# A change to a kernel

A Trainium2 kernel in raw Bass. Each change is traced through the code before it is run; then its result is given, and at the end why.

## The inputs

From the reference program:

~~~python
D_MODEL = 1024
BATCH = 1
SEQ = 256
DEPTH = 1
SSM_GROUP = 16
SSM_STATE = 64
SSM_WIDTH = D_MODEL // 2
SSM_GROUPS = SSM_WIDTH // SSM_GROUP
HEAD_DIM = 64
N_HEADS = D_MODEL // HEAD_DIM
N_KV = N_HEADS // 4
HPG = N_HEADS // N_KV
ATTN_WIDTH = N_HEADS * HEAD_DIM
KV_WIDTH = N_KV * HEAD_DIM
CMP_BLOCK = 32
CMP_STRIDE = 16
CMP_HIDDEN = 4 * HEAD_DIM
SLC_BLOCK = 64
SLC_TOPK = 16
WINDOW = 512
Q_CHUNK = 64
FORCED_SCORE = 1e4
IN_WIDTH = ATTN_WIDTH + 6 * KV_WIDTH + 3 * N_HEADS + SSM_WIDTH + 2 * D_MODEL
N_GROUPS = 4
EXP_PER_GROUP = 8
N_EXPERTS = N_GROUPS * EXP_PER_GROUP
TOPK_IN_GROUP = 2
D_EXPERT = D_MODEL // 4
MOE_BLOCK = 128
EPS = 1e-6
NEG = -1e30
GRID_W = 64
CTX_LEN = 256
NA_HEADS = 8
NA_WIN_R = 8
NA_WIN_C = 16
GQA_HEADS = 8
GQA_KV_HEADS = 2
Q_BLOCK = 128
ROPE_THETA = 10000.0
N_EXPERTS_2 = 32
TOP_K = 4
D_FF = D_MODEL
SWIGLU_LIMIT = 7.0
SWIGLU_ALPHA = 1.702
EXPERT_BLOCK = 128
NORM_EPS = 1e-6
NA_WIDTH = NA_HEADS * HEAD_DIM
IN_COLS = sum(IN_SPLITS)
def setup_inputs(seed=0):
    out = dict(first_inputs(seed))
    for name, value in second_inputs(seed + 1).items():
        if name != "x":
            out[name + "_2"] = value
    return out
def setup_inputs(seed=0):
    import zlib
    import numpy as np
    out = dict(_drawn_inputs(seed))
    spreads = {}
    factors = {'ada_b': 2.86,
     'norm1_g': 8.0,
     'ssm_lam_re': 8.0,
     'ssm_lam_im': 3.211,
     'ssm_log_dt': 3.302,
     'ssm_b_re': 4.525,
     'ssm_b_im': 6.224,
     'ssm_c_re': 5.281,
     'ssm_c_im': 4.282,
     'nsa_cmp_pos': 8.0,
     'norm2_g': 2.701,
     'moe_b_group': 8.0,
     'moe_b_expert': 7.041,
     'g_pre_mix_2': 2.766,
     'g_post_ffn_2': 4.008,
     'rpb_2': 4.691,
     'g_qnorm_2': 4.212,
     'g_knorm_2': 6.384,
     'b_router_2': 3.074,
     'b_gu_2': 8.0,
     'b_dn_2': 8.0}
    for name, (base, spread) in spreads.items():
        noise = np.random.default_rng([zlib.crc32(name.encode()), seed]).standard_normal(out[name].shape)
        drawn = base * np.exp(spread * noise) if base else spread * noise
        out[name] = __import__('jax').numpy.asarray(drawn.astype(out[name].dtype))
    for name, factor in factors.items():
        out[name] = (out[name] * factor).astype(out[name].dtype)
    return out
~~~

## The kernel

This version passes the check below. Parts that the changes do not touch are left out, as marked.

~~~python
from contextlib import ExitStack
import numpy as np
# ... lines 3 to 8 stand in the diff
AX = mybir.AxisListType
P = 128
T = 256
D = 1024
KD = D // P
TT = T // P
HD = 64
NCMP = 15
# ... lines 17 to 27 left out
CONST = {}
def constants():
    p = np.arange(P)
    parts = {}
    parts["ident"] = np.eye(P)
    parts["ones"] = np.ones((P, P))
    parts["causal"] = np.where(p[None, :] > p[:, None], NEG, 0.0)
    t = (np.arange(TT)[None, :] * P + p[:, None])
    end = np.arange(NCMP) * 16 + 31
    parts["cmpmask"] = np.where(end[None, None, :] <= t[:, :, None], 0.0, NEG).reshape(P, -1)
# ... lines 38 to 42 left out
    parts["time"] = np.broadcast_to(np.arange(T)[None, :], (P, T))
# ... lines 44 to 55 left out
    at, cols = 0, []
# ... lines 57 to 66 left out
    def mark(self, sem, key):
        name = self.names[id(sem)]
        assert (name, key) not in self.values, (name, key)
        self.n[name] = self.values[name, key] = self.n.get(name, 0) + 1
        return 1
    def nth(self, sem, key):
        return 1 if self.known is None else self.known[self.names[id(sem)], key]
def program(nc, A, const, out, known):
    counts = Counts(known)
    mark, nth = counts.mark, counts.nth
    with ExitStack() as ctx:
# ... lines 78 to 86 left out
        def cst(name, a=None, b=None):
            at, n = CONST[name]
            return K[:, at + (a or 0):at + (n if b is None else b)]
        ring = sb("ring", [P, RING, SLOT])
        xT = sb("xT", [P, KD, T])
        hT = sb("hT", [P, KD, 2 * T])
# ... lines 93 to 107 left out
        ps = ctx.enter_context(nc.psum_tensor("ps", [P, 8, 512], F32))
# ... lines 109 to 117 left out
        class Lay:
            def __init__(self, at=0):
                self.at = at
            def __call__(self, *shape):
                v = carve(self.at, *shape)
                self.at += int(np.prod(shape))
                return v
        L = Lay()
        qT = L(KD, T)
        kslc = L(4, T)
        kwin = L(4, T)
        vslc = L(TT, 256)
        vwin = L(TT, 256)
        gates = L(TT, 48)
        uT = L(4, T)
        kcT = L(60)
        vcN = L(4, HD)
        s_at = L.at
        kcmp = hN[:, 0, :].rearrange("p (g t) -> p g t", t=T)
        vcmp = hN[:, 1, :].rearrange("p (g t) -> p g t", t=T)
        bbT = L(2, 4, P)
        cT = L(2, 4, P)
        yT = L(4, T)
        fr = [L(T), L(T)]
        tabs = [L(2, T), L(2, T)]
        sa = L(2, T)
        sb_ = L(2, T)
        sw = L(2, T)
        sz = L(2, T)
        ss2 = [L(2, T), L(2, T)]
        hid = L(TT, P)
        small = L(24, 16)
        assert L.at <= ARENA, L.at
# ... lines 151 to 156 stand in the diff
        bR = carve(2048, 2, 256)
        bbuf = carve(2560, 2, 256)
        LA = Lay(s_at)
        Eb = [LA(1024), LA(1024)]
        PT = [LA(1024), LA(1024)]
        sgl = LA(2, 2, T)
        mgd = hN[:, :, :].rearrange("p a b -> p (a b)").rearrange("p (k t) -> p k t", t=T)
        yS = LA(4, T)
        oT = LA(KD, T)
# ... lines 166 to 176 left out
        at2 = L2.at
# ... lines 178 to 186 left out
        M = Lay()
# ... lines 188 to 196 left out
        glu = M(512)
# ... lines 198 to 218 left out
        def chunk(key, src, *shape):
            chunks.append((key, src, shape))
        def mod_chunk(g, k):
            w = A["ada_w" if g < 3 else "w_mod_2"][k * P:(k + 1) * P, (g % 3) * 2048:(g % 3 + 1) * 2048]
            chunk(("mod", g, k), w.rearrange("p (m c) -> p m c", c=512), 4, 512)
# ... lines 224 to 228 left out
        IN1 = [("u", 0, 2608), ("u", 1, 2864)] + [("q", c, c * 256) for c in range(4)] + \
              [("kcmp", 0, 1024), ("vcmp", 0, 1280), ("kslc", 0, 1536), ("kwin", 0, 2048),
               ("vslc", 0, 1792), ("vwin", 0, 2304)]
        for i, (n, c, at) in enumerate(IN1):
            chunk((n, c), wcols("w_in", at, at + 256), KD, 256)
            if i >= 1:
                mod_chunks(2 * i - 2, 2)
        chunk(("ng", 0), wcols("w_in", 2560, 2608), KD, 48)
        mod_chunks(22, 2)
        for kv in range(2):
            w = A["nsa_cmp_w1"][kv].rearrange("(c p) h -> p c h", p=P)
# ... lines 240 to 249 stand in the diff
        for c in range(4):
            chunk(("wo", c), wcols("w_out", c * 256, c * 256 + 256), KD, 256)
        n_front1 = len(chunks)
        moe1_at = n_front1
# ... lines 254 to 257 left out
        for n, c, at in IN2:
            chunk((n + "2", c), wcols("w_in_2", at, at + 256), KD, 256)
        for c in range(4):
            chunk(("ga2", c), wcols("w_in_2", 2304 + c * 256, 2560 + c * 256), KD, 256)
            chunk(("gb2", c), wcols("w_in_2", 3328 + c * 256, 3584 + c * 256), KD, 256)
            if c % 2 == 0:
                for x in "ab":
                    chunk(("oo" + x, c // 2), A["w_out_" + x + "_2"][:, c * 256:c * 256 + 512].rearrange("(k p) c -> p k c", p=P), 4, 512)
        for c in range(4):
            chunk(("w_o2", c), wcols("w_o_2", c * 256, c * 256 + 256), KD, 256)
        moe2_at = front2_at + len(chunks) - n1
        index = {}
        for i, (key, _, _) in enumerate(chunks):
# ... lines 271 to 276 left out
        def weights(eng, key):
            i = index[key]
            eng.wait_ge(full[i % RING], 16 * (i // RING + 1))
            return slot_ap(i, chunks[i if i < n1 else i - front2_at + n1][2])
# ... lines 281 to 289 left out
        xin = sem("x_in")
        filled = signal("psum_filled")
        emptied = signal("psum_emptied")
        vemptied = signal("psum_emptied_by_vector")
        madeV = signal("made_by_vector")
        madeA = signal("made_by_scalar")
# ... lines 296 to 299 left out
        S = {(n, kind): {x: sem(f"moe{n}_{kind}_{x}") for x in STEPS} for n in (1, 2) for kind in ("first", "more")}
# ... lines 301 to 315 left out
        def mm(*a, start, stop, **k):
            ins = nc.tensor.matmul(*a, start=start, stop=stop, **k)
            if pending[0] and start and not stop:
                ins.then_inc(freed, pending[0])
                pending[0] = 0
            return ins
# ... lines 322 to 347 left out
        for n, k in enumerate(("ssm_c_re", "ssm_c_im")):
            src = A[k].rearrange("g h p -> (g h) p").rearrange("(t q) p -> q t p", q=P)
            dst = cR[:, n, :].rearrange("p (t s c) -> p t s c", t=4, s=2)
# ... lines 351 to 363 left out
        def _(sp):
            sp.dma_start(K[:, :], const[:, :]).then_inc(xin, 16)
            sp.dma_start(hN[:, :, :], A["x"].rearrange("(a p) d -> p a d", p=P)).then_inc(xin, 16)
# ... lines 367 to 370 left out
            def load_moe1(group, wait):
# ... lines 372 to 382 left out
            for i in range(n1, len(chunks)):
                key, src, shape = chunks[i]
                at = index[key]
# ... lines 386 to 388 left out
                else:
                    sp.wait_ge(freed, n1 + at - RING - front2_at + 1)
                sp.dma_start(slot_ap(at, shape), src).then_inc(full[at % RING], 16)
# ... lines 392 to 416 left out
        def _(g):
            for dst, src in smalls:
                g.dma_start(dst, src).then_inc(tables_in, 16)
            g.wait_ge(madeA, nth(madeA, "cols"))
            for kv in range(2):
                g.wait_ge(emptied, nth(emptied, ("p1", 6 + kv)))
# ... lines 423 to 446 left out
        def _(pe):
            ident = cst("ident")
# ... lines 449 to 453 left out
            pe.wait_ge(xin, 32)
# ... lines 455 to 469 left out
            def modulation(g, k):
                w = weights(pe, ("mod", g, k))
                if k == 0 and g >= 1:
                    pe.wait_ge(emptied, nth(emptied, ("mod rows", g - 1)))
# ... lines 474 to 481 left out
            def turn_modulation(g):
                pe.wait_ge(emptied, nth(emptied, ("mod rows", g)))
                if g >= 1:
                    pe.wait_ge(vemptied if g == 1 else emptied, nth(vemptied if g == 1 else emptied, ("mod columns", g - 1)))
# ... lines 486 to 503 left out
            def take_bank():
                b = turn[0] % 2
                g = turn[0]
                if g >= 2:
                    pe.wait_ge(emptied, nth(emptied, ("p1", g - 2)))
# ... lines 509 to 527 left out
            def ssm_in(j):
                if j >= 2:
                    pe.wait_ge(vemptied, nth(vemptied, ("bu", j - 2)))
                elif j == 0:
                    pe.wait_ge(emptied, nth(emptied, "cT"))
# ... lines 533 to 552 left out
            def freeing(n=1):
                pending[0] += n
# ... lines 555 to 585 left out
            pe.wait_ge(emptied, nth(emptied, ("p1", turn[0] - 1)))
# ... lines 587 to 593 left out
            freeing(4)
# ... lines 595 to 606 left out
            for g in range(4):
                for m in range(2):
                    last = mm(ps[0:NCMP, 1, g * HD:(g + 1) * HD], hid[:, m, 64 + g * NCMP:64 + (g + 1) * NCMP], w2c[:, 1, m, :],
# ... lines 610 to 615 left out
            def seg(n, u):
                if n == 1:
                    g, tt, a = u
                    return (4, 16 if a == "cmp" else P * (tt + 1))
                return (2, 512)
            def scores(n, i, u):
                b = 2 * (i % 2)
                if i >= 2:
                    pe.wait_ge(madeA, nth(madeA, ("exp", n, i - 2)))
# ... lines 625 to 643 stand in the diff
                        q = (qaT if a == "na" else qbT)[64 * s:64 * s + 64, hp, tt * P:(tt + 1) * P]
                        kk = kaT[64 * s:64 * s + 64, hp, :] if a == "na" else kbT[64 * s:64 * s + 64, hp // 2, :]
                        o = ps[:, b + s, :]
                        last = mm(o, q, kk, start=True, stop=True)
                        if a == "na":
                            last = mm(o[:, 0:T], cst("mirror"), nab2[:, 2 * hp + s, :], start=False, stop=True, skip_group_check=True)
                last.then_inc(filled, mark(filled, ("S", n, i)))
            def turned(n, i, u):
# ... lines 652 to 655 left out
                ns, nk = seg(n, u)
                if nk == 16:
                    for s in range(ns):
                        last = nc.tensor.transpose(ps[0:NCMP, 4, s * P:(s + 1) * P], E_[:, s * 16:s * 16 + NCMP], ident)
                else:
                    for kb in range(nk // P):
                        for s in range(ns):
                            x = kb * ns + s
                            last = transpose(ps[:, 4 + x // 4, (x % 4) * P:(x % 4 + 1) * P], E_[:, s * nk + kb * P:s * nk + (kb + 1) * P])
                last.then_inc(filled, mark(filled, ("T", n, i)))
            def values(n, i, u):
                pe.wait_ge(madeA, nth(madeA, ("PT", n, i)))
                ns, nk = seg(n, u)
                pt = (PT if n == 1 else PT2)[i % 2].rearrange("p (k s q) -> p k s q", s=ns, q=P)
                if n == 1:
# ... lines 671 to 683 stand in the diff
                else:
                    a, hp, tt = u
                    if i >= 2:
                        pe.wait_ge(emptied, nth(emptied, ("O", n, i - 2)))
                    for par in range(2):
                        o = ps[64 * par:64 * par + 64, 6 + i % 2, 0:P]
                        for kb in range(4):
                            h = 2 * hp + par
# ... lines 692 to 697 stand in the diff
                turned(n, 0, units[0])
                for i, u in enumerate(units):
                    if i + 2 < len(units):
# ... lines 701 to 706 stand in the diff
            pe.wait_ge(madeA, nth(madeA, "kc"))
            pe.wait_ge(madeV, nth(madeV, "yD"))
            pe.wait_ge(emptied, nth(emptied, ("mod columns", 5)))
            attention(1, units1)
            w = weights(pe, ("glu", 0))
            for m in range(4):
                for k in range(4):
                    last = mm(ps[:, m // 2, (m % 2) * T:(m % 2 + 1) * T], w[:, k, m * P:(m + 1) * P], yS[:, k, :],
                              start=k == 0, stop=k == 3)
            last.then_inc(filled, mark(filled, "z"))
            freeing()
# ... lines 718 to 754 stand in the diff
                freeing()
            def moe_front(n, wr, nr, rbias):
                key = f"f{n}"
                sumsq(key, 0, hT[:, :, T:2 * T])
                pe.wait_ge(madeV, nth(madeV, "h" + key))
                for tt in range(TT):
                    for k in range(KD):
                        mm(ps[:, 5, tt * 64:tt * 64 + nr], hT[:, k, tt * P:(tt + 1) * P], wr[:, k, :], start=k == 0, stop=False)
                    last = mm(ps[:, 5, tt * 64:tt * 64 + nr], ones[0:1, :], rbias, start=False, stop=True)
                last.then_inc(filled, mark(filled, "logits" + key))
                for tt in range(TT):
                    for k in range(KD):
                        last = transpose(ps[:, 1 + tt * 2 + k // 4, (k % 4) * P:(k % 4 + 1) * P], hT[:, k, tt * P:(tt + 1) * P])
                last.then_inc(filled, mark(filled, "hN" + key))
                pe.wait_ge(madeV, nth(madeV, "chosen" + key))
                for tt in range(TT):
                    mm(ps[:, 5, 128 + tt * E:128 + (tt + 1) * E], cst("before"), Am[:, tt, :], start=True, stop=tt == 0)
# ... lines 772 to 959 left out
            def bank2():
                g = turn2[0]
                if g >= 4:
                    pe.wait_ge(emptied, nth(emptied, ("p2", g - 4)))
# ... lines 964 to 1008 left out
            pe.wait_ge(emptied, nth(emptied, "kbT"))
            pe.wait_ge(emptied, nth(emptied, ("p2", turn2[0] - 1)))
            pe.wait_ge(madeV, nth(madeV, ("bias", 0)))
            attention(2, units2)
            pe.wait_ge(emptied, nth(emptied, ("O", 2, len(units2) - 1)))
            for c in range(4):
# ... lines 1015 to 1025 left out
                for n in range(2):
                    for m in range(2):
                        mc = (c % 2) * 2 + m
# ... lines 1029 to 1056 left out
        def _(act_):
            a = nc.scalar.activation
            for dst, src in vectors:
                act_.dma_start(dst, src).then_inc(small_in, 16)
            def copy(dst, src, scale=1.0):
                return a(dst, src, ACT.Copy, scale=scale)
            def sqrt(key, dst):
                act_.wait_ge(madeV, nth(madeV, ("var", key)))
                a(dst, dst, ACT.Sqrt).then_inc(madeA, mark(madeA, ("std", key)))
            def square(key, src):
                a(hT[:, :, T:2 * T], src, ACT.Square).then_inc(madeA, mark(madeA, ("sq", key)))
# ... lines 1068 to 1077 left out
            act_.drain()
# ... lines 1079 to 1081 left out
            act_.drain()
            a(csil[:, :], cols[:, 0, 104:128], ACT.Sigmoid).then_inc(madeA, mark(madeA, "cols"))
# ... lines 1084 to 1089 left out
            def mod_rows(g):
                act_.wait_ge(filled, nth(filled, ("mod rows", g)))
                copy(mod_row.rearrange("p a b -> p (a b)"), ps[:, 3, :]).then_inc(emptied, mark(emptied, ("mod rows", g)))
            def mod_columns(g):
# ... lines 1094 to 1100 left out
                last.then_inc(emptied, mark(emptied, ("mod columns", g)))
# ... lines 1102 to 1115 left out
            def ssm_matrices():
# ... lines 1117 to 1119 left out
                last.then_inc(emptied, mark(emptied, "bbT"))
# ... lines 1121 to 1123 left out
                last.then_inc(emptied, mark(emptied, "cT"))
            turn = [0]
            nsin = [0]
            def take(fn):
                g = turn[0]
                act_.wait_ge(filled, nth(filled, ("p1", g)))
                fn(ps[:, g % 2, :]).then_inc(emptied, mark(emptied, ("p1", g)))
                turn[0] += 1
            def sines():
# ... lines 1133 to 1140 left out
                act_.drain()
# ... lines 1142 to 1144 left out
            for i, (n, c, _) in enumerate(IN1):
                if n in ("u", "q"):
                    dst = (uT if n == "u" else qT)[:, 2 * c:2 * c + 2, :]
                    take(lambda b: copy(dst, two(b), 0.125 if n == "q" else 1.0))
                elif n in ("kslc", "kwin"):
                    dst = kslc if n == "kslc" else kwin
# ... lines 1151 to 1181 left out
            copy(hid.rearrange("p a b -> p (a b)"), ps[:, 1, 0:256]).then_inc(madeA, mark(madeA, "hid"))
# ... lines 1183 to 1186 left out
            copy(vcN[0:NCMP, :, :].rearrange("p a b -> p (a b)"), ps[0:NCMP, 1, 0:256]).then_inc(madeA, mark(madeA, "kc"))
# ... lines 1188 to 1193 left out
            def seg(n, u):
                if n == 1:
                    g, tt, x = u
                    return (4, 16 if x == "cmp" else P * (tt + 1))
                return (2, 512)
            def exp(n, i, u):
# ... lines 1200 to 1202 left out
                ns, nk = seg(n, u)
                e_ = (Eb if n == 1 else E2)[i % 2]
                m = NCMP if nk == 16 else nk
                for s in range(ns):
                    bank, at = (2 * (i % 2) + s // 2, (s % 2) * nk) if n == 1 else (2 * (i % 2) + s, 0)
                    last = a(e_[:, s * nk:s * nk + m], ps[:, bank, at:at + m], ACT.Exp,
                             bias=stat[:, i % 2, s:s + 1], accum_out=stat[:, i % 2, 4 + s:5 + s])
                last.then_inc(madeA, mark(madeA, ("exp", n, i)))
            def turned(n, i, u):
                act_.wait_ge(filled, nth(filled, ("T", n, i)))
                ns, nk = seg(n, u)
                pt = (PT if n == 1 else PT2)[i % 2]
                if nk == 16:
                    last = copy(pt[0:NCMP, 0:4 * P], ps[0:NCMP, 4, :])
                else:
                    w = ns * nk
                    last = copy(pt[:, 0:w], ps[:, 4:6, :].rearrange("p a b -> p (a b)")[:, 0:w])
                last.then_inc(madeA, mark(madeA, ("PT", n, i)))
            def outs(n, i, u):
                if n == 1:
# ... lines 1223 to 1225 left out
                    act_.wait_ge(filled, nth(filled, ("O", n, i)))
                    last = copy(oT[:, 2 * g:2 * g + 2, tt * P:(tt + 1) * P], ps[:, 6, 0:2 * P].rearrange("p (a b) -> p a b", a=2))
                else:
                    x, hp, tt = u
# ... lines 1230 to 1235 stand in the diff
                turned(n, 0, units[0])
# ... lines 1237 to 1242 stand in the diff
            def sigmoids(key, c, prev):
                act_.wait_ge(filled, nth(filled, (key, c)))
                if c >= 1:
                    act_.wait_ge(madeV, nth(madeV, (prev, c - 1)))
                for n in range(2):
                    last = a(sgl[:, n, :, :].rearrange("p a b -> p (a b)"), ps[:, 2 + n, :], ACT.Sigmoid)
                last.then_inc(madeA, mark(madeA, ("sgl", key, c)))
            def moe_front(key, do_square=True):
# ... lines 1251 to 1255 left out
                for tt in range(TT):
                    for q in range(2):
                        if key == "f1":
                            last = copy(hN[:, tt, :].rearrange("t (k p) -> t k p", p=P)[:, :, q * 64:(q + 1) * 64],
                                        ps[:, 1 + tt * 2 + q, :].rearrange("t (p k) -> t k p", k=KD))
                        else:
                            last = copy(hN[:, tt, q * 512:(q + 1) * 512], ps[:, 1 + tt * 2 + q, :])
# ... lines 1263 to 1269 left out
            def moe(n):
                s, x = S[n, "first"], S[n, "more"]
                w = 512 if n == 2 else 256
                def block_of(s, q, onehotT):
                    act_.wait_ge(s["glu"], q)
                    a(sg[:, 0:w], glu[:, 0:w], ACT.Sigmoid, scale=1.702 if n == 2 else 1.0).then_inc(s["sig"], 1)
                    act_.wait_ge(s["turned"], q)
                    copy(actT.rearrange("p a b -> p (a b)")[:, 0:w], ps[:, 3, 0:w]).then_inc(s["actT"], 1)
                    act_.wait_ge(s["spreadT"], q)
                    copy(onehotT, ps[:, 3, T:2 * T] if n == 1 else ps[:, 1, 0:T]).then_inc(s["spread"], 1)
                run_experts(act_, n, lambda it, u, e, q, b: block_of(x, q + 1, ohtM),
                            lambda it, u, e: block_of(s, e + 1, ohtF[u % 2]))
# ... lines 1282 to 1291 stand in the diff
            square("fin", xT[:, :, :])
            sqrt("fin", rstd[:, 0:T])
            act_.wait_ge(madeV, nth(madeV, "x2"))
            square("n2", xT[:, :, :])
            sqrt("n2", rstd[:, 0:T])
            act_.wait_ge(filled, nth(filled, "ctx"))
            for tt in range(TT):
                for q in range(2):
                    last = copy(hT[:, 4 * q:4 * q + 4, T + tt * P:T + (tt + 1) * P], ps[:, 1 + tt * 2 + q, :].rearrange("p (k t) -> p k t", t=P))
            act_.drain()
            a(mgd, hT[:, :, T:2 * T], ACT.Square).then_inc(madeA, mark(madeA, ("sq", "ctx")))
            sqrt("ctx", rstd[:, T:2 * T])
            turn2 = [0]
            def take2(fn):
                g = turn2[0]
                act_.wait_ge(filled, nth(filled, ("p2", g)))
                fn(ps[:, g % 4, :]).then_inc(emptied, mark(emptied, ("p2", g)))
                turn2[0] += 1
            for h in range(2):
                def kv_b(b):
                    copy(kbN[:, 2 * h:2 * h + 2, :], two(b)[:, :, 0:P])
                    return copy(vbN[:, 2 * h:2 * h + 2, :], two(b)[:, :, P:2 * P])
                take2(kv_b)
            for c in range(2):
                take2(lambda b: copy(qbN[:, :, c * 256:(c + 1) * 256], two(b)))
            sqrt("heads", rn[:, 0:24])
            for m in range(4):
                take2(lambda b: copy(kaT[:, m, :], b))
            for c in range(2):
                for h in range(2):
                    take2(lambda b: copy(vN[:, 2 * h:2 * h + 2, c * 256:(c + 1) * 256], two(b)))
            for c in range(2):
                take2(lambda b: copy(qaT[:, 2 * c:2 * c + 2, :], two(b), 0.125))
            act_.wait_ge(filled, nth(filled, "qbT"))
            for n in range(2):
                last = copy(qbT[:, 2 * n:2 * n + 2, :], two(ps[:, 4 + n, :]), 0.125)
# ... lines 1328 to 1331 left out
            copy(kbT[0:64, 1, :], ps[0:64, 7, :]).then_inc(emptied, mark(emptied, "kbT"))
# ... lines 1333 to 1335 left out
            for c in range(4):
                act_.wait_ge(filled, nth(filled, ("y2", c)))
                copy(o2[:, 2 * c:2 * c + 2, :], two(ps[:, 4 + c, :]))
                last = a(hT[:, 2 * c:2 * c + 2, T:2 * T], two(ps[:, 4 + c, :]), ACT.Square)
# ... lines 1340 to 1344 left out
            for c in range(4):
                copy(o2[:, 2 * c:2 * c + 2, :], two(ps[:, 4 + c, :]))
                last = a(hT[:, 2 * c:2 * c + 2, T:2 * T], two(ps[:, 4 + c, :]), ACT.Square)
# ... lines 1348 to 1350 left out
            for tt in range(TT):
                for q in range(2):
                    last = copy(hN[:, tt, q * 512:(q + 1) * 512], ps[:, 1 + tt * 2 + q, :])
            last.then_inc(madeA, mark(madeA, "out"))
        @block.vector
        def _(v):
            V = nc.vector
            tt_, ts, stt = V.tensor_tensor, V.tensor_scalar, V.scalar_tensor_tensor
            def B(x, n):
                return x[:, :, None].broadcast_to([P, x.shape[1], n])
            def over(x, n):
                return x[:, None, :].broadcast_to([P, n, x.shape[1]])
            def rms(key, bank, dst, n=D):
                v.wait_ge(filled, nth(filled, ("ss", key)))
                ts(dst, ps[:, bank, 0:T], 1.0 / n, EPS, ALU.mult, ALU.add).then_inc(madeV, mark(madeV, ("var", key)))
                v.wait_ge(madeA, nth(madeA, ("std", key)))
                V.reciprocal(dst, dst)
                v.drain()
            def modulate(dst, src, r, gs, sh, key):
                for k in range(KD):
                    last = stt(dst[:, k, :], src[:, k, :], gs[:, k:k + 1], r, ALU.mult, ALU.mult)
                if sh is not None:
                    v.drain()
                    for k in range(KD):
# ... lines 1375 to 1380 stand in the diff
            v.wait_ge(madeA, nth(madeA, "cols"))
            tt_(csil[:, :], csil[:, :], cols[:, 0, 104:128], ALU.mult)
            v.drain()
            V.tensor_copy(cpad[:, :, 0:3], csil.rearrange("p (r k) -> p k r", k=KD)).then_inc(madeV, mark(madeV, "csil"))
            rms("n1", 5, rstd[:, 0:T])
            tt_(hT[:, :, 0:T], xT[:, :, :], over(rstd[:, 0:T], KD), ALU.mult)
# ... lines 1387 to 1389 left out
            def step(ins):
                v.drain()
# ... lines 1392 to 1419 left out
            v.drain()
            stt(gain[:, 0, :], mod1[:, 8:16], 1.0, cols[:, 0, 48:56], ALU.add, ALU.mult).then_inc(madeV, mark(madeV, "gain1"))
            v.drain()
# ... lines 1423 to 1443 left out
            def fraction(j):
# ... lines 1445 to 1449 left out
                stt(f, cst("time"), th, f, ALU.mult, ALU.subtract).then_inc(madeV, mark(madeV, ("fr", j)))
            fraction(0)
            fraction(1)
            for j in range(16):
# ... lines 1454 to 1463 left out
                v.drain()
# ... lines 1465 to 1488 left out
            def maxima(n, i, u):
                v.wait_ge(filled, nth(filled, ("S", n, i)))
                ns, nk = seg(n, u)
                sc = ps[:, 2 * (i % 2):2 * (i % 2) + 2, 0:ns * nk // 2].rearrange("p a (s k) -> p a s k", k=nk)
                m = NCMP if nk == 16 else nk
                dst = stat[:, i % 2, 0:ns].rearrange("p (a s) -> p a s", a=2)
                V.tensor_reduce(dst, sc[:, :, :, 0:m], AX.X, ALU.max, negate=True).then_inc(madeV, mark(madeV, ("mx", n, i)))
            def normalise(n, i, u):
                v.wait_ge(madeA, nth(madeA, ("exp", n, i)))
                ns, nk = seg(n, u)
# ... lines 1499 to 1501 left out
                if n == 1:
                    g, tt, x = u
                    at = ("cmp", "slc", "win").index(x) * 16 + 4 * g
                    c2 = c.rearrange("p (par half) -> p par half", par=2)
                    step(tt_(c2, c2, gates[:, tt, at:at + 4].rearrange("p (half par) -> p par half", par=2), ALU.mult))
                    if x == "cmp":
                        step(ts(c, c, cst("cmprow", tt, tt + 1), None, ALU.mult))
                e_ = view((Eb if n == 1 else E2)[i % 2], ns, nk)
                m = NCMP if nk == 16 else nk
                tt_(e_, e_, B(c, m), ALU.mult).then_inc(madeV, mark(madeV, ("P", n, i)))
            def bias(tt):
                v.wait_ge(bias_in[tt], 256)
                x = nab2[:, :, :].rearrange("p h (r c) -> p (h r) c", c=64)
                tt_(x, x, over(cst("namask"), 32), ALU.add).then_inc(madeV, mark(madeV, ("bias", tt)))
            def attention(n, units):
                maxima(n, 0, units[0])
                maxima(n, 1, units[1])
                normalise(n, 0, units[0])
                for i, u in enumerate(units):
                    if i + 1 < len(units):
                        normalise(n, i + 1, units[i + 1])
                    if n == 2 and i == 6:
                        bias(1)
                    if i + 2 < len(units):
                        maxima(n, i + 2, units[i + 2])
            v.wait_ge(emptied, nth(emptied, ("p1", 12)))
            attention(1, units1)
            def merge(key, gkey, out_key):
                for c in range(4):
                    v.wait_ge(madeA, nth(madeA, ("sgl", gkey, c)))
                    v.wait_ge(filled, nth(filled, (key, c)))
                    for n in range(2):
                        s_ = sgl[:, n, :, :].rearrange("p a b -> p (a b)")
                        tt_(s_, ps[:, n, :], s_, ALU.mult)
# ... lines 1536 to 1548 stand in the diff
                    k = 2 * c + m
                    last = stt(xT[:, k, :], ps[:, 4 + c, m * T:(m + 1) * T], mod1[:, 16 + k:17 + k], xT[:, k, :], ALU.mult, ALU.add)
            last.then_inc(madeV, mark(madeV, "xf1"))
            def top(scores, n, kth, chosen, a1, a2):
                x = a1[:, 0:n * n].rearrange("p (i j) -> p i j", j=n)
                y = a2[:, 0:n * n].rearrange("p (i j) -> p i j", j=n)
                mine, other = B(scores, n), over(scores, n)
                idx = cst("time", 0, n)
# ... lines 1557 to 1563 left out
            def top_experts(scores, kth, chosen, tt):
# ... lines 1565 to 1571 left out
                step(V.tensor_tensor_scan(cum, cst("ones", 0, E), eq, 0.0, ALU.mult, ALU.add))
# ... lines 1573 to 1575 left out
            def moe_front(key, gs, sh, nr):
                rms(key, 0, rstd[:, 0:T])
                modulate(hT[:, :, 0:T], xT[:, :, :], rstd[:, 0:T], gs, sh, "h" + key)
# ... lines 1579 to 1637 left out
            def moe(n):
# ... lines 1639 to 1663 left out
                def xs_out(s, dst):
                    V.tensor_copy(dst.rearrange("p a b -> p (a b)"), ps[:, 0, :]).then_inc(s["xs"], 1)
# ... lines 1666 to 1669 left out
                def ys_out(s, dst, dst1):
# ... lines 1671 to 1673 left out
                    else:
                        V.tensor_copy(dst, ps[:, 3, :]).then_inc(s["ys"], 1)
                def select(dst, e):
                    V.tensor_copy(dst, cst("ident")[:, bass.ds(e, 1)].broadcast_to([P, SLOTS[2]]))
                def units(s, q):
                    v.wait_ge(s["hidden"], q)
                    if n == 1:
                        V.tensor_copy(glu[:, 0:w], ps[:, 1, 0:w]).then_inc(s["glu"], 1)
                        v.drain()
                        tt_(lin[:, 0:w], ps[:, 1, w:2 * w], glu[:, 0:w], ALU.mult)
                    else:
                        ts(glu, ps[:, 1, :], 7.0, None, ALU.min).then_inc(s["glu"], 1)
                        ts(lin, ps[:, 2, :], 7.0, -7.0, ALU.min, ALU.max)
                        v.drain()
                        stt(lin, lin, 1.0, glu, ALU.add, ALU.mult)
                    v.drain()
# ... lines 1690 to 1735 left out
            v.drain()
# ... lines 1737 to 1740 left out
            v.wait_ge(emptied, nth(emptied, ("p2", 3)))
# ... lines 1742 to 1754 left out
            for x, x1, x2, nh in ((qbN, qt1, qt2, 8), (kbN, kt1, qt2, 2)):
                for tt in range(TT):
# ... lines 1757 to 1763 left out
                    v.drain()
# ... lines 1765 to 1802 left out
        A = {name: nc.dram_tensor(f"in_{name}_dram", shape, F32, kind="ExternalInput").ap()
             for name, shape in shapes.items()}
# ... lines 1805 to 1809 left out
~~~

## The check

Each version is built for the chip and then run in the instruction-level simulator with its race detector on. The run must end, and the outputs must be finite and agree with the reference within bounds. A version can fail by a data race, a semaphore race, a deadlock, NaN or inf, wrong values, a read of memory that it has not written, or a refusal by the build. The simulator fills memory that was never written with NaN and refuses most reads of bytes that still belong to an earlier tile.

## Change 1, to the kernel above

~~~diff
--- before.py
+++ after.py
@@ -3,6 +3,7 @@
 import concourse.bass as bass
 from concourse import mybir
 F32 = mybir.dt.float32
+BF16 = mybir.dt.bfloat16
 I32 = mybir.dt.int32
 ALU = mybir.AluOpType
 ACT = mybir.ActivationFunctionType
@@ -151,6 +152,8 @@
         cpad = L(KD, 32)
         hidR = L(256)
         mod_row = L(4, P)
+        low = L(144).bitcast(BF16)
+        ident16, causal16, cmpmask16 = low[:, 0:P], low[:, P:2 * P], low[:, 2 * P:2 * P + TT * NCMP]
         blocks = [[hT[:, 4 * kv + c // 4, T + (c % 4) * 64:T + (c % 4 + 1) * 64] for c in range(16)] for kv in range(2)]
         bd = carve(0, 2, 4 * P)
         cR = carve(1024, 2, 4 * P)
@@ -240,10 +243,11 @@
             for c in range(2):
                 chunk(("cw1", kv, c), w[:, 8 * c:8 * c + 8, :], 8, 256)
         mod_chunks(24, 16)
-        chunk(("glu", 0), A["ssm_w_glu"].rearrange("(k p) c -> p k c", p=P), 4, 512)
         for c in range(4):
             chunk(("mga", c), wcols("w_in", 3120 + c * 256, 3376 + c * 256), KD, 256)
             chunk(("mgs", c), wcols("w_in", 4144 + c * 256, 4400 + c * 256), KD, 256)
+        chunk(("glu", 0), A["ssm_w_glu"].rearrange("(k p) c -> p k c", p=P), 4, 512)
+        for c in range(4):
             chunk(("no", c), wcols("nsa_w_o", c * 256, c * 256 + 256), KD, 256)
             if c % 2 == 0:
                 chunk(("so", c // 2), A["ssm_w_o"][:, c * 256:c * 256 + 512].rearrange("(k p) c -> p k c", p=P), 4, 512)
@@ -625,19 +629,23 @@
                 if n == 1:
                     g, tt, a = u
                     nk = seg(1, u)[1]
-                    for s in range(4):
-                        par, half = s // 2, s % 2
-                        hb = 64 * par
-                        q = qT[hb:hb + 64, 2 * g + half, tt * P:(tt + 1) * P]
-                        o = ps[:, b + par, half * nk:(half + 1) * nk]
-                        if a == "cmp":
-                            o = o[:, 0:NCMP]
-                            mm(o, q, kcT[hb:hb + 64, g * NCMP:(g + 1) * NCMP], start=True, stop=False)
-                            last = mm(o, ident, cst("cmpmask", tt * NCMP, (tt + 1) * NCMP), start=False, stop=True)
-                        else:
-                            kk = (kslc if a == "slc" else kwin)[hb:hb + 64, g, 0:nk]
-                            mm(o, q, kk, start=True, stop=True)
-                            last = mm(o[:, nk - P:nk], ident, cst("causal"), start=False, stop=True, skip_group_check=True)
+                    if a == "cmp":
+                        mask, at, w = cmpmask16[:, tt * NCMP:(tt + 1) * NCMP], 0, NCMP
+                    else:
+                        mask, at, w = causal16, nk - P, P
+                    for par in range(2):
+                        o = ps[:, b + par, 0:2 * nk].rearrange("p (h k) -> p h k", h=2)[:, :, at:at + w]
+                        mm(o, ident16, mask[:, None, :].broadcast_to([P, 2, w]), start=True, stop=False, skip_group_check=True)
+                    for half in range(2):
+                        for par in range(2):
+                            hb = 64 * par
+                            q = qT[hb:hb + 64, 2 * g + half, tt * P:(tt + 1) * P]
+                            o = ps[:, b + par, half * nk:(half + 1) * nk]
+                            if a == "cmp":
+                                kk = kcT[hb:hb + 64, g * NCMP:(g + 1) * NCMP]
+                            else:
+                                kk = (kslc if a == "slc" else kwin)[hb:hb + 64, g, 0:nk]
+                            last = mm(o[:, 0:NCMP] if a == "cmp" else o, q, kk, start=False, stop=half == 1, skip_group_check=True)
                 else:
                     a, hp, tt = u
                     for s in range(2):
@@ -671,13 +679,13 @@
                     g, tt, a = u
                     if a == "cmp" and i >= 3:
                         pe.wait_ge(emptied, nth(emptied, ("O", n, i - 1)))
-                    for par in range(2):
-                        o = ps[64 * par:64 * par + 64, 6, 0:2 * P]
-                        if a == "cmp":
-                            last = mm(o, vcN[0:NCMP, g, :], pt[0:NCMP, 0, 2 * par:2 * par + 2, :], start=True, stop=False, skip_group_check=True)
-                        else:
-                            v = vslc if a == "slc" else vwin
-                            for kb in range(nk // P):
+                    for kb in range(1 if a == "cmp" else nk // P):
+                        for par in range(2):
+                            o = ps[64 * par:64 * par + 64, 6, 0:2 * P]
+                            if a == "cmp":
+                                last = mm(o, vcN[0:NCMP, g, :], pt[0:NCMP, 0, 2 * par:2 * par + 2, :], start=True, stop=False, skip_group_check=True)
+                            else:
+                                v = vslc if a == "slc" else vwin
                                 last = mm(o, v[:, kb, g * HD:(g + 1) * HD], pt[:, kb, 2 * par:2 * par + 2, :], start=False,
                                           stop=a == "win" and kb == nk // P - 1, skip_group_check=True)
                     last.then_inc(filled, mark(filled, ("O", n, i)))
@@ -692,6 +700,21 @@
                             v = vN[:, kb, h * HD:(h + 1) * HD] if a == "na" else vbN[:, kb, (hp // 2) * HD:(hp // 2 + 1) * HD]
                             last = mm(o, v, pt[:, kb, par, :], start=kb == 0, stop=kb == 3)
                     last.then_inc(filled, mark(filled, ("O", n, i)))
+            gate_at = [0, None]
+            def gate_products(n):
+                for i in range(gate_at[0], gate_at[0] + n):
+                    group, k = i // KD, i % KD
+                    c, x, m = group // 4, group // 2 % 2, group % 2
+                    if i % (2 * KD) == 0:
+                        gate_at[1] = weights(pe, (("mga", "mgs")[x], c))
+                    if k == 0 and group >= 2:
+                        pe.wait_ge(emptied, nth(emptied, ("gate", group - 2)))
+                    last = mm(ps[:, 7, m * T:(m + 1) * T], gate_at[1][:, k, m * P:(m + 1) * P], hT[:, k, 0:T], start=k == 0, stop=k == KD - 1)
+                    if k == KD - 1:
+                        last.then_inc(filled, mark(filled, ("gate", group)))
+                        if m == 1:
+                            freeing()
+                gate_at[0] += n
             def attention(n, units):
                 scores(n, 0, units[0])
                 scores(n, 1, units[1])
@@ -701,6 +724,8 @@
                         if n == 2 and units[i + 2] == ("na", 0, 1):
                             pe.wait_ge(madeV, nth(madeV, ("bias", 1)))
                         scores(n, i + 2, units[i + 2])
+                    if n == 1:
+                        gate_products(128 * (i + 1) // len(units) - 128 * i // len(units))
                     if i + 1 < len(units):
                         turned(n, i + 1, units[i + 1])
                     values(n, i, u)
@@ -718,37 +743,32 @@
             pe.wait_ge(emptied, nth(emptied, ("O", 1, len(units1) - 1)))
             so = None
             for c in range(4):
-                if c >= 1:
-                    pe.wait_ge(madeV, nth(madeV, ("mgd", c - 1)))
+                b = 2 * ((c + 1) % 2)
+                if c >= 2:
+                    pe.wait_ge(madeV, nth(madeV, ("mgd", c - 2)))
                 if c % 2 == 0:
                     so = weights(pe, ("so", c // 2))
-                for n, key in enumerate(("mga", "mgs")):
-                    w = weights(pe, (key, c))
-                    for m in range(2):
-                        for k in range(KD):
-                            last = mm(ps[:, 2 + n, m * T:(m + 1) * T], w[:, k, m * P:(m + 1) * P], hT[:, k, 0:T],
-                                      start=k == 0, stop=k == KD - 1)
-                last.then_inc(filled, mark(filled, ("gates", c)))
-                if c == 0:
-                    pe.wait_ge(madeV, nth(madeV, "yS"))
                 w = weights(pe, ("no", c))
                 for m in range(2):
                     for k in range(KD):
-                        last = mm(ps[:, 0, m * T:(m + 1) * T], w[:, k, m * P:(m + 1) * P], oT[:, k, :],
+                        last = mm(ps[:, b, m * T:(m + 1) * T], w[:, k, m * P:(m + 1) * P], oT[:, k, :],
                                   start=k == 0, stop=k == KD - 1)
+                if c == 0:
+                    pe.wait_ge(madeV, nth(madeV, "yS"))
                 for m in range(2):
                     mc = (c % 2) * 2 + m
                     for k in range(4):
-                        last = mm(ps[:, 1, m * T:(m + 1) * T], so[:, k, mc * P:(mc + 1) * P], yS[:, k, :],
+                        last = mm(ps[:, b + 1, m * T:(m + 1) * T], so[:, k, mc * P:(mc + 1) * P], yS[:, k, :],
                                   start=k == 0, stop=k == 3)
                 last.then_inc(filled, mark(filled, ("branch", c)))
-                freeing(3 if c % 2 == 0 else 4)
+                freeing(1 if c % 2 == 0 else 2)
+            pe.wait_ge(madeV, nth(madeV, ("mgd", 2)))
             for c in range(4):
-                if c == 0:
-                    pe.wait_ge(madeV, nth(madeV, ("mgd", 3)))
                 w = weights(pe, ("wo", c))
                 for m in range(2):
                     for k in range(KD):
+                        if c == 0 and m == 0 and k == 6:
+                            pe.wait_ge(madeV, nth(madeV, ("mgd", 3)))
                         last = mm(ps[:, 4 + c, m * T:(m + 1) * T], w[:, k, m * P:(m + 1) * P], mgd[:, k, :],
                                   start=k == 0, stop=k == KD - 1)
                 last.then_inc(filled, mark(filled, ("tm", c)))
@@ -1230,6 +1250,16 @@
                     act_.wait_ge(filled, nth(filled, ("O", n, i)))
                     last = copy(o2[:, (0 if x == "na" else 4) + hp, tt * P:(tt + 1) * P], ps[:, 6 + i % 2, 0:P])
                 last.then_inc(emptied, mark(emptied, ("O", n, i)))
+            gate_at = [0]
+            def gate_products(n):
+                for i in range(gate_at[0], gate_at[0] + n):
+                    group, k = i // KD, i % KD
+                    if k == KD - 1:
+                        c, x, m = group // 4, group // 2 % 2, group % 2
+                        act_.wait_ge(filled, nth(filled, ("gate", group)))
+                        dst = mgd[:, 2 * c + m, :] if x == 0 else hT[:, 2 * c + m, T:2 * T]
+                        copy(dst, ps[:, 7, m * T:(m + 1) * T]).then_inc(emptied, mark(emptied, ("gate", group)))
+                gate_at[0] += n
             def attention(n, units):
                 exp(n, 0, units[0])
                 exp(n, 1, units[1])
@@ -1237,6 +1267,8 @@
                 for i, u in enumerate(units):
                     if i + 2 < len(units):
                         exp(n, i + 2, units[i + 2])
+                    if n == 1:
+                        gate_products(128 * (i + 1) // len(units) - 128 * i // len(units))
                     if i + 1 < len(units):
                         turned(n, i + 1, units[i + 1])
                     outs(n, i, u)
@@ -1282,10 +1314,10 @@
             attention(1, units1)
             act_.wait_ge(filled, nth(filled, "z"))
             for m in range(2):
-                last = a(mgd[:, 2 * m:2 * m + 2, :].rearrange("p a b -> p (a b)"), ps[:, m, :], ACT.Sigmoid)
+                last = a(sgl[:, m, :, :].rearrange("p a b -> p (a b)"), ps[:, m, :], ACT.Sigmoid)
             last.then_inc(madeA, mark(madeA, "ysig"))
-            for c in range(4):
-                sigmoids("gates", c, "mgd")
+            a(mgd[:, :, :], mgd[:, :, :], ACT.Sigmoid)
+            a(hT[:, :, T:2 * T], hT[:, :, T:2 * T], ACT.Sigmoid).then_inc(madeA, mark(madeA, "sgl"))
             moe_front("f1")
             moe(1)
             act_.wait_ge(madeV, nth(madeV, "moe1 out"))
@@ -1375,6 +1407,10 @@
                         last = ts(dst[:, k, :], dst[:, k, :], sh[:, k:k + 1], None, ALU.add)
                 last.then_inc(madeV, mark(madeV, key))
             V.memset(cpad, 0.0)
+            v.wait_ge(xin, 32)
+            V.tensor_copy(ident16, cst("ident"))
+            V.tensor_copy(causal16, cst("causal"))
+            V.tensor_copy(cmpmask16, cst("cmpmask"))
             v.wait_ge(small_in, SMALL)
             V.tensor_copy(packs[32:48, 2, :].rearrange("p (s c) -> p s c", s=2),
                                      dt2[32:48, :, None].broadcast_to([16, 2, 64])).then_inc(madeV, mark(madeV, "dt rows"))
@@ -1536,13 +1572,21 @@
                     v.drain()
                     tt_(mgd[:, 2 * c:2 * c + 2, :], sgl[:, 0, :, :], sgl[:, 1, :, :], ALU.add).then_inc(madeV, mark(madeV, (out_key, c)))
             v.wait_ge(madeA, nth(madeA, "ysig"))
-            tt_(yS, yS, mgd[:, 0:4, :], ALU.mult).then_inc(madeV, mark(madeV, "yS"))
+            tt_(yS, yS, sgl.rearrange("p a b c -> p (a b) c"), ALU.mult).then_inc(madeV, mark(madeV, "yS"))
             tt_(mod1[:, 16:48], mod1[:, 16:48], cols[:, 0, 16:48], ALU.add)
             tt_(mod2[:, :, :], mod2[:, :, :], B(cols[:, 1, 0:48], 2), ALU.add)
             v.drain()
             stt(gain[:, 1, :], mod1[:, 32:40], 1.0, cols[:, 0, 56:64], ALU.add, ALU.mult)
             v.drain()
-            merge("branch", "gates", "mgd")
+            v.wait_ge(madeA, nth(madeA, "sgl"))
+            for c in range(4):
+                v.wait_ge(filled, nth(filled, ("branch", c)))
+                b = 2 * ((c + 1) % 2)
+                for n, x in ((0, mgd[:, 2 * c:2 * c + 2, :]), (1, hT[:, 2 * c:2 * c + 2, T:2 * T])):
+                    tt_(x, ps[:, b + n, :].rearrange("p (m t) -> p m t", t=T), x, ALU.mult)
+                v.drain()
+                x = mgd[:, 2 * c:2 * c + 2, :]
+                tt_(x, x, hT[:, 2 * c:2 * c + 2, T:2 * T], ALU.add).then_inc(madeV, mark(madeV, ("mgd", c)))
             for c in range(4):
                 v.wait_ge(filled, nth(filled, ("tm", c)))
                 for m in range(2):
~~~

### Trace

**Step 1. Hunks in order.**
- BF16 is defined. `low = L(144).bitcast(BF16)` adds arena space, with views `ident16`, `causal16` and `cmpmask16`.
- The `glu` chunk moves behind the eight `mga`/`mgs` chunks.
- `scores`, n == 1: the mask product comes first in bf16, then q·k with start=False, in banks b and b+1.
- `values`: the `par` and `kb` loops are swapped, in bank 6.
- PE `gate_products`: 128 matmuls into bank 7, spread over attention 1, with `filled`/`emptied` keys ("gate", group).
- PE merge: branches alternate banks 2,3 and 0,1. `freeing` becomes 1 or 2, and the ("mgd", c-2) waits are new.
- ACT `gate_products`: copies bank 7 halves to `mgd` or `hT[..., T:2T]`.
- ACT after attention: z sigmoids go to `sgl`, then sigmoids run in place on `mgd` and `hT[..., T:2T]`.
- V: three casting copies after `xin` 32. `yS` uses `sgl`, and the merge multiplies into `mgd` and `hT`.

**Step 2. Space and bytes of `low`.** 144 fp32 words are 288 bf16 elements. The views need 128 + 128 + 2·15 = 286, which fits. From zero, L counts 6556 up to `s_at`, then 8320 through `small`, then 256 + 256 + 512, so `low` spans 16024 to 16168. ARENA is not printed. Does the attention overlay cover `low`? The printed LA items total 1024·4 + 1024 + 1024 + 2048 = 8192 from 6556, ending at 14748. That is below 16024. Other overlays are left out.

**Step 3. Mask written before its read.** V waits `xin` 32, then writes the views, then increments later `madeV` keys. PE waits for "yD" on `madeV` before `attention(1, units1)`. That closes the order.

**Step 4. Mask-first accumulation.** Take slc, nk = 256: the view selects columns 128..255 and 384..511 of bank b. start=True clears the bank's written bits and sets them for those columns only. The later q·k with start=False adds there and overwrites at 0..127 and 256..383, as the Trainium skill's PSUM page states for clear bits. For cmp, columns 0..14 and 16..30 are masked and added. Both operands of the mask matmul are bf16 and the output is fp32. -1e30 is within bf16 range. Could two row tiles meet in one bank? par 0 (rows 0-63) writes only b and par 1 (rows 64-127) writes only b+1, so no.

**Step 5. `values` swap.** par selects the output partitions 0-63 or 64-127, in different quadrants. Bits are per quadrant, so interleaving the two sums is harmless. cmp still opens with start=True for each par.

**Step 6. Ring accounting.** Chunk order is mga0, mgs0 ... mgs3, glu, no0, so0, no1, no2, so1, no3. PE takes them in the same order. The gates free one at each m == 1 (8 in all), glu one, then 1, 2, 1, 2. The sum is 15, equal to the chunk count. `pending` lands on the next matmul with start and not stop, and both mask and gate k == 0 qualify. No wait needs a chunk still pending unless RING is tiny, and RING is not printed.

**Step 7. Can PE and ACT deadlock?** units1 has 4·2·3 = 24 units if every (g, tt, branch) is present. Call 0 does 5 steps, call 1 does steps 5..9, and call 23 does 122..127. PE's wait for group - 2 names a copy that ACT makes in the same or an earlier call, and its own filled signal comes earlier still. ACT's order of exp, gate, turned, outs mirrors PE's. No cycle appears.

**Step 8. Bank 7 between PE and ACT.** In call 1, step 7 ends group 0 (`k == KD - 1`), which increments `filled`. ACT then runs `copy(dst, ps[:, 7, m * T:(m + 1) * T])` on columns 0..255. Step 8 starts group 1 at once with `mm(ps[:, 7, m * T:(m + 1) * T], ...)` on columns 256..511. What holds it back? `if k == 0 and group >= 2` does not apply to group 1, and for group 2 the wait names group 0 while group 1 is still being read. The columns are disjoint, but the bank and all four quadrants are the same. The PSUM page says a TensorE write and a ScalarE read on one bank and quadrant collide even at disjoint columns, and asks for semaphores by bank. Nothing orders these accesses, and the pattern repeats at nearly every group boundary.

**Step 9. In-place sigmoids on ACT.** Group 13 (c=3, x=0, m=1) writes `mgd[:, 7, :]`. PE waits for its `emptied` before group 15, and ACT waits for filled group 15, so `mgd` is ordered. Groups 14 and 15 write `hT[:, 6, T:2T]` and `hT[:, 7, T:2T]`. Which wait covers those before `a(hT[:, :, T:2 * T], hT[:, :, T:2 * T], ACT.Sigmoid)`? ACT waits filled O(23) and filled "z". PE's z products wait on neither gate copy, since `pe.wait_ge(emptied, nth(emptied, ("O", 1, len(units1) - 1)))` comes after "z" is filled. No `act_.drain()` stands between. Elsewhere the kernel drains ACT between a copy into `hT[..., T:]` and the Square that reads it. The skill's Vector page also says a same-engine read after write needs a semaphore, though it measured adjacent operations; here an O copy and three sigmoids intervene. This is a second unordered pair.

**Step 10. Merge and remaining waits.** c=0 uses banks 2,3 after the last exp. c=1 uses 0,1, last read by the z sigmoids, and the "yS" wait at c == 0 covers them. c=2 waits mgd 0 and c=3 waits mgd 1. `wo` reads `mgd` rows 0..5 after mgd 2 and row 6 on after mgd 3. V drains between multiply and add. V reads the sigmoids after "sgl". These hold.

**Step 11. Old contents of `mgd` and `hT[..., T:2T]`.** `blocks`, made from `kcmp` and `vcmp`, are consumed by the compression products, which PE issues before attention. ACT's gate copies wait on later PE work. The SSM users in left-out lines cannot be judged.

**Step 12. Weighing.** Arithmetic, counts and ring order appear sound. Two orderings are missing. The first met is bank 7: ACT reads group 0 while PE, with no wait, writes group 1 of the same bank. The second is the undrained sigmoid over `hT` rows 6 and 7. Both are unordered accesses to one memory, so the forecast is a data race with a PSUM bank conflict. The doubt left is whether the detector judges PSUM by bank and whether it counts same-engine distance.

Verdict before the run: it fails with a data race (chance of passing: 14 in 100).

### Result

The version failed with a data race.

~~~text
PsumBankConflict: PSUM bank conflict (core 0): Activation READ(ps) and the earlier PE WRITE(ps) both use PSUM bank 7, partitions 0-31, and nothing orders them: the earlier instruction is PE instruction #621 and engine Activation is only synchronized with PE instructions through #619.
Prior Instruction I-1358 :  PE Matmult out=[dt.float32@ps_set+3840:[[4096, 128], [1, 256]]] in=[dt.float32@hT_set+512:[[4096, 128], [1, 256]], dt.float32@ring_set+10624:[[24576, 128], [1, 128]]] start_tensor_calc=False stop_tensor_calc=False tile_size=(128, 128) tile_position=(0, 0) 
Current Instruction I-4647 : ACT Activation wait:S[psum_filled]>=73 out=[dt.float32@hN_set:[[2048, 128], [1, 256]]] in=[dt.float32@ps_set+3584:[[4096, 128], [1, 256]], 0, 1, 0] func=ActivationFunctionType.Copy  update:S[psum_emptied]++1
~~~

## Trying a fix

Step 8 found it: ACT I-4647, waiting `psum_filled` >= 73, reads group 0 at `ps`+3584; PE #621 (I-1358) writes group 1, k = 1, at +3840, ordered only through #619. A `group - 1` wait fits the only spare bank; a drain cures step 9's pair.

~~~diff
--- before.py
+++ after.py
@@ -708,6 +708,6 @@
                     if i % (2 * KD) == 0:
                         gate_at[1] = weights(pe, (("mga", "mgs")[x], c))
-                    if k == 0 and group >= 2:
-                        pe.wait_ge(emptied, nth(emptied, ("gate", group - 2)))
+                    if k == 0 and group >= 1:
+                        pe.wait_ge(emptied, nth(emptied, ("gate", group - 1)))
                     last = mm(ps[:, 7, m * T:(m + 1) * T], gate_at[1][:, k, m * P:(m + 1) * P], hT[:, k, 0:T], start=k == 0, stop=k == KD - 1)
                     if k == KD - 1:
@@ -1317,4 +1317,5 @@
                 last = a(sgl[:, m, :, :].rearrange("p a b -> p (a b)"), ps[:, m, :], ACT.Sigmoid)
             last.then_inc(madeA, mark(madeA, "ysig"))
+            act_.drain()
             a(mgd[:, :, :], mgd[:, :, :], ACT.Sigmoid)
             a(hT[:, :, T:2 * T], hT[:, :, T:2 * T], ACT.Sigmoid).then_inc(madeA, mark(madeA, "sgl"))
~~~

Every new group now starts after ACT has emptied the previous one, so bank 7 has one user at a time. ACT reaches that copy after signals that PE has already issued, so no cycle appears, and no semaphore count changes. The drain orders the last gate copies before the in-place sigmoids. The remaining risk is a fault that the early stop hid, chiefly an overlay or ring size in left-out lines, or the bf16 mask accumulation. Chance of passing: 83 in 100.

The patched version passed the check.

The run confirms the `group - 1` wait: nothing in the check objects to bank 7 any more, and no deadlock or second fault showed. The patch cures the conflict, and the patched version was not run on a chip. It gives up PE filling one half of the bank while ACT empties the other, which was the fault itself. The drain was never tested alone. Of the gate copies, only group 15's has no wait that orders it before the in-place sigmoids, and the run does not show whether the drain was needed there.

## Why change 1 failed

The deciding rule is in the message and the Trainium skill's PSUM page: order engines by bank and quadrant, not by address. Before the change the gates filled banks 2 and 3, and PE's wait for `("mgd", c - 1)` came after ACT's sigmoids had read both. On a chip the harm comes whenever the two accesses overlap in time: the page measures it as `PSUM_COLLISION`, status 1004, mostly with wrong read data.

The trace in hindsight. The forecast was right, and step 8 decided it: the same pair of groups, bank and missing wait.

Step 2 is false in "`low` spans 16024 to 16168": 6556 + 8320 + 1024 gives 15900, so `low` ends at 16044. It still lies above 14748.

Step 6 is false in "PE takes them in the same order": PE takes `so` 0 before `no` 0 and `so` 1 before `no` 2. The total of 15 holds.

Step 9 is too wide in "PE's z products wait on neither gate copy". With 24 units, ACT copies group 14 in call 22, before `turned` of unit 23, and PE's `values` of unit 23 waits for that `("PT", n, i)`, ahead of the z products. Only group 15's copy, into `hT` row 7, has no such wait behind it.

Whether the checker would object to that second pair stays open. The failing run stopped before it, and the patched version puts an `act_.drain()` before the in-place sigmoids.

The result settles that the checker judges PSUM by bank. ARENA in step 2, RING in step 6 and the SSM users in step 11 rested on left-out lines; the pass of the patched version shows no fault from them.

To carry over. When a change makes TensorE fill some columns of a PSUM bank while another engine empties other columns on the same partitions, check that each new write waits for the latest read of that bank and quadrant; a wait two groups back protects only if the two groups lie in different banks or quadrants.
